# A change to a kernel

A Trainium2 kernel in raw Bass. Each change is traced through the code before it is run; then its result is given, and at the end why.

## The inputs

From the reference program:

~~~python
D_MODEL = 1024
BATCH = 1
SEQ = 512
DEPTH = 1
A_HEADS = 8
A_HEAD_DIM = 128
A_WIDTH = A_HEADS * A_HEAD_DIM
IDX_HEADS = 8
IDX_DIM = 64
TOPK_MAX = 256
Q_BLOCK = 64
B_HEADS = 8
B_KEY_DIM = 128
B_VAL_DIM = 128
B_QK_WIDTH = B_HEADS * B_KEY_DIM
B_V_WIDTH = B_HEADS * B_VAL_DIM
CONV_WIDTH = 4
CHUNK = 64
ROPE_THETA = 500000.0
ROPE_FRACTION = 4
EPS = 1e-6
SPLIT_SIZES = (A_WIDTH, A_WIDTH, A_WIDTH, A_WIDTH,
               IDX_HEADS * IDX_DIM, IDX_DIM, IDX_HEADS,
               B_QK_WIDTH, B_QK_WIDTH, B_V_WIDTH, B_V_WIDTH, B_HEADS, B_HEADS,
               D_MODEL, D_MODEL)
D_IN = 4 * A_WIDTH + IDX_HEADS * IDX_DIM + IDX_DIM + IDX_HEADS + 2 * B_QK_WIDTH + 2 * B_V_WIDTH + 2 * B_HEADS + 2 * D_MODEL
kernel_name = "hybrid_dsa_gdn_gated_merge_block"
_drawn_inputs = setup_inputs
def setup_inputs(seed: int = 0) -> dict:
    key = jax.random.key(seed)
    ks = jax.random.split(key, 20)
    nrm = jax.random.normal
    d = D_MODEL
    conv_ch = 2 * B_QK_WIDTH + B_V_WIDTH
    dt = jnp.exp(jax.random.uniform(ks[10], (DEPTH, B_HEADS), minval=np.log(1e-3), maxval=np.log(1e-1)))
    return {
        "x": nrm(ks[0], (BATCH, SEQ, d), jnp.float32),
        "c": nrm(ks[1], (BATCH, d), jnp.float32),
        "positions": (jnp.arange(SEQ, dtype=jnp.int32)[None, :]
                      + jax.random.randint(ks[2], (BATCH, 1), 0, 1024, dtype=jnp.int32)),
        "w_ada": nrm(ks[3], (DEPTH, d, 3 * d), jnp.float32) * (0.5 * d ** -0.5),
        "b_ada": nrm(ks[4], (DEPTH, 3 * d), jnp.float32) * 0.01,
        "pre_norm_gain": 1.0 + 0.05 * nrm(ks[5], (DEPTH, d), jnp.float32),
        "post_norm_gain": 1.0 + 0.05 * nrm(ks[6], (DEPTH, d), jnp.float32),
        "w_in": nrm(ks[7], (DEPTH, d, D_IN), jnp.float32) * d ** -0.5,
        "idx_k_ln_gain": 1.0 + 0.05 * nrm(ks[8], (DEPTH, IDX_DIM), jnp.float32),
        "idx_k_ln_bias": 0.02 * nrm(ks[9], (DEPTH, IDX_DIM), jnp.float32),
        "dn_conv_w": nrm(ks[11], (DEPTH, CONV_WIDTH, conv_ch), jnp.float32) * CONV_WIDTH ** -0.5,
        "dn_a_log": jnp.log(jax.random.uniform(ks[12], (DEPTH, B_HEADS), minval=1.0, maxval=16.0)),
        "dn_dt_bias": dt + jnp.log(-jnp.expm1(-dt)),
        "dn_norm_gain": 1.0 + 0.05 * nrm(ks[13], (DEPTH, B_VAL_DIM), jnp.float32),
        "w_a_out": nrm(ks[14], (DEPTH, A_WIDTH, d), jnp.float32) * A_WIDTH ** -0.5,
        "w_b_out": nrm(ks[15], (DEPTH, B_V_WIDTH, d), jnp.float32) * B_V_WIDTH ** -0.5,
        "w_o": nrm(ks[16], (DEPTH, d, d), jnp.float32) * d ** -0.5,
    }
def setup_inputs(seed=0):
    import zlib
    import numpy as np
    out = dict(_drawn_inputs(seed))
    spreads = {}
    factors = {'b_ada': 3.62, 'idx_k_ln_gain': 4.176, 'idx_k_ln_bias': 6.978, 'dn_norm_gain': 2.752}
    for name, (base, spread) in spreads.items():
        noise = np.random.default_rng([zlib.crc32(name.encode()), seed]).standard_normal(out[name].shape)
        drawn = base * np.exp(spread * noise) if base else spread * noise
        out[name] = __import__('jax').numpy.asarray(drawn.astype(out[name].dtype))
    for name, factor in factors.items():
        out[name] = (out[name] * factor).astype(out[name].dtype)
    return out
~~~

## The kernel

This version passes the check below. Parts that the changes do not touch are left out, as marked.

~~~python
from contextlib import ExitStack
import numpy as np
import concourse.bass as bass
from concourse import mybir
ALU = mybir.AluOpType
ACT = mybir.ActivationFunctionType
AX_X = mybir.AxisListType.X
F32 = mybir.dt.float32
F32R = mybir.dt.float32r
BF16 = mybir.dt.bfloat16
I32 = mybir.dt.int32
P = 128
D = 1024
S = 512
KT = D // P
NT = S // P
HEADS = 8
HD = 128
IDX_HEADS, IDX_DIM = 8, 64
TOPK = min(256, S // 4)
CONV = 4
THETA = 500000.0
EPS = 1e-6
AW = HEADS * HD
COL_AQ, COL_AK, COL_AV, COL_AZ = 0, AW, 2 * AW, 3 * AW
COL_IQ = 4 * AW
COL_IK = COL_IQ + IDX_HEADS * IDX_DIM
COL_BQ = COL_IK + IDX_DIM + IDX_HEADS
COL_BK, COL_BV, COL_BZ = COL_BQ + AW, COL_BQ + 2 * AW, COL_BQ + 3 * AW
COL_BETA = COL_BQ + 4 * AW
COL_GA = COL_BETA + 2 * HEADS
COL_GB = COL_GA + D
D_IN = COL_GB + D
N_SMALL = IDX_DIM + IDX_HEADS + 2 * HEADS
SM_IW, SM_BETA, SM_DECAY = IDX_DIM, IDX_DIM + IDX_HEADS, IDX_DIM + IDX_HEADS + HEADS
FILL = -1.0e38
TAKEN = -3.0e38
MASKED = -1.0e30
LEVELS = [1, 2, 4, 8, 16, 32, 64]
(C_ID, C_TRIU, C_LOW, C_TRIL, C_FILL, C_MASKED, C_ONES, C_NEG1LOW, C_NEG) = range(9)
N_CST = C_NEG + len(LEVELS)
R_CONV, R_GAIN, R_BADA, R_C = 0, CONV * 24, CONV * 24 + 8, CONV * 24 + 24
R2_LNG, R2_LNB, R2_NG = 0, 1, 2
U_SMALL, U_IQ, U_GATE, U_LOOP = 0, 1, 5, 13
Q_LOOP = 5
ITERS = 3 * 8
Q_OUT = Q_LOOP + 4 * ITERS
U_OUT = U_LOOP + 4 * ITERS
RING = 4
OUT_COLS = [0, 128, 384, 256, 512, 640, 896, 768]
ROUNDS = 16
# ... lines 52 to 74 left out
    def __init__(self, sem, steps, ahead=0):
        self.sem, self.steps, self.made, self.ahead = sem, list(steps), 0, ahead
        assert len(set(self.steps)) == len(self.steps)
    def at(self, step, h=0):
        return self.sem, (h + self.ahead) * len(self.steps) + (self.steps.index(step) + 1)
    def count_ahead(self, eng):
        eng.sem_inc(self.sem, self.ahead * len(self.steps))
    def inc(self, step):
        assert self.steps[self.made % len(self.steps)] == step, (step, self.steps[self.made % len(self.steps)])
        self.made += 1
        return self.sem, 1
def before_first(h):
    return isinstance(h, int) and h < 0
def build(nc, x, c, positions, w_ada, b_ada, pre_gain, post_gain, w_in, ln_gain, ln_bias, conv_w, a_log, dt_bias,
          norm_gain, w_a_out, w_b_out, w_o, cst_in, cols_in, out):
    with ExitStack() as ctx:
        program(nc, ctx, x, c, positions, w_ada, b_ada, pre_gain, post_gain, w_in, ln_gain, ln_bias, conv_w, a_log,
                dt_bias, norm_gain, w_a_out, w_b_out, w_o, cst_in, cols_in, out)
def program(nc, ctx, x, c, positions, w_ada, b_ada, pre_gain, post_gain, w_in, ln_gain, ln_bias, conv_w, a_log,
            dt_bias, norm_gain, w_a_out, w_b_out, w_o, cst_in, cols_in, out):
    cursor = [-(-nc.sbuf_base // 64) * 64]
    def place(name, shape, dt=F32, at=None):
        size = int(np.prod(shape[1:])) * (2 if dt == BF16 else 4)
        size = -(-size // 64) * 64
        if at is None:
            at = cursor[0]
            cursor[0] += size
        t = nc.alloc_sbuf_tensor_at(name, list(shape), dt, offset=at)
        ends[name] = at + size
        return t
# ... lines 105 to 115 left out
    gsc = place("gsc", [P, 10, NT, HEADS])
# ... lines 117 to 131 left out
    U = place("U", [P, 2, NT, P])
    vb = place("vb", [P, 2, NT, P])
    kd = place("kd", [P, 2, NT, P])
    intra = place("intra", [P, 2, NT, P])
    qe = place("qe", [P, 2, S])
    kbe = place("kbe", [P, 2, NT, P])
    zb_at = cursor[0]
    zb = place("zb", [P, 2, S])
    work0 = cursor[0]
    rows = place("rows", [P, 3, 3 + S + 1])
    y3 = place("y3", [P, 3, S])
    yy_at = cursor[0]
    yy = place("yy", [P, 2, NT, P])
    kn = place("kn", [P, NT, P])
    kT = place("kT", [P, S])
    E = place("E", [P, S])
    L = place("L", [P, NT, P])
    T = place("T", [P, NT, P])
    after_solve = cursor[0]
    zraw_at = cursor[0]
    zraw = place("zraw", [P, S])
    tz = place("tz", [P, S])
    wTn_at = cursor[0]
    wTn = place("wTn", [P, S])
    o_tok = place("o_tok", [P, NT, P])
    state = place("state", [P, P])
    vnew = place("vnew", [P, P])
# ... lines 159 to 165 left out
    sst = place("sst", [P, 2, 8])
# ... lines 167 to 169 left out
    cursor[0] = work0
# ... lines 171 to 176 left out
    cursor[0] = par0 + HEADS * S * 4
# ... lines 178 to 199 left out
    cursor[0] = par0
# ... lines 201 to 207 left out
    cursor[0] = yy_at
# ... lines 209 to 216 left out
    ps = ctx.enter_context(nc.psum_tensor("ps", [P, 8, S], F32))
    def bank(b):
        return ps[:, b, :]
    def tiles(ap):
        return ap.rearrange("p (i f) -> p i f", i=NT)
    ident, triu, ones = cst[:, C_ID, :], cst[:, C_TRIU, :], cst[:, C_ONES, :]
    def over_tiles(block):
        return cst[:, block:block + 1, :].to_broadcast([P, NT, P])
    G, GC, GL, BETA, EGC, EKD, EGL, BEGC, HBETA, TMP = range(10)
    def gh(slot, h, n=P):
        v = gsc[:, slot, :, bass.ds(h, 1)] if not isinstance(h, int) else gsc[:, slot, :, h:h + 1]
        return v.to_broadcast([P, NT, n]) if n > 1 else v
    def gcol(slot, h, i):
        return gsc[:, slot, i, bass.ds(h, 1)] if not isinstance(h, int) else gsc[:, slot, i, h:h + 1]
    def per_tile(ap, n=P):
        return ap.unsqueeze(2).to_broadcast([P, NT, n])
    def gflat(slot, h):
        return gh(slot, h, 1)
    def pcol_at(n, h):
        return pcol[:, 0, n + h:n + h + 1] if isinstance(h, int) else pcol[:, 0, bass.ds(h + n, 1)]
    def head_slot(buf, h):
        return buf[:, h, :]
    def blk(i):
        return slice(i * P, (i + 1) * P)
    def sem(name):
        return ctx.enter_context(nc.semaphore(name))
    def steps(name, names, ahead=0):
        return Steps(sem(name), names, ahead)
# ... lines 245 to 252 left out
    LV = LEVELS[1:]
# ... lines 254 to 266 left out
    idx_dve = steps("idx_dve", ["sm", "mu", "mus", "cent", "csq", "var", "iw", "z", "az", "kd0", "kd1", "beta", "sp1", "sp", "g"]
                    + [f"{a}{n}" for n in range(4) for a in ("sh", "ss")]
                    + ["kx", "ksh", "kss", "kcc", "kE", "kO", "gc", "dkd", "begc", "hbeta"] + [f"ad{n}" for n in range(4)]
                    + [f"s{hd}_{qt}" for hd in range(8) for qt in (1, 2, 3)]
                    + [f"{a}{qt}" for qt in (1, 2, 3) for a in ("tril", "fill")] + ["m0", "gb", "gp"])
# ... lines 272 to 276 left out
    solve_pe = steps("solve_pe", ["k", "q", "P", "v", "kn", "gram", "qk", "LT"]
                 + [f"{a}{s}" for s in LV for a in (("Z", "dU", "dT") if s < 64 else ("Z", "dU"))])
    solve_act = steps("solve_act", [f"k{i}" for i in range(NT)] + ["E"] + [f"q{i}" for i in range(NT)] + ["dec", "kT"])
    solve_dve = steps("solve_dve", ["kn", "y1", "yup", "ylo", "kbe", "kd", "vb", "L", "A", "T0", "T1", "U0", "U1"]
                  + [f"{a}{s}" for s in LV for a in (("Z", "U", "T") if s < 64 else ("Z", "U"))])
    solve_pool = steps("solve_pool", ["gbt", "msk", "rnk", "sbe", "skd", "mlow", "beta", "mup", "msq", "rnq", "qe"])
    scan_pe = steps("scan_pe", ["wT", "V0", "O0", "S0", "V1", "O1", "S1", "V2", "O2", "S2", "V3", "O3", "oT"], 1)
    scan_act = steps("scan_act", ["wTn", "o0", "o1", "o2", "o3", "so0", "so1", "so2", "so3"], 1)
    scan_dve = steps("scan_dve", ["vn0", "st0", "vn1", "st1", "vn2", "st2", "vn3", "on", "og"], 1)
    scan_pool = steps("scan_pool", ["r2", "ms", "ms2", "rs", "f"], 1)
    a_mask = steps("a_mask", ["m1", "m2", "m3"])
    a_act = steps("a_act", ["q", "k", "v", "z", "tanh"])
# ... lines 289 to 301 left out
    def passed(eng):
        eng.sem_inc(waits_passed, 1)
    def q_of(it, j):
        return Q_LOOP + 4 * it + j
    def raw_value(slot, round_):
        return (round_ + 1) * 16 + (16 if slot == 0 else 0)
# ... lines 308 to 327 left out
        def columns(w, col):
            return w.rearrange("(k p) n -> p k n", p=P)[:, :, bass.ds(col, P)]
# ... lines 330 to 346 left out
        def load(it, j, src):
            slot = (1 + j) % RING
            if isinstance(it, int) and it == 0:
                sp.wait_ge(*idx_pe.at(f"gate{4 + j}"))
            else:
                sp.wait_ge(lo_made, q_of(it, j) - RING + 1)
                passed(sp)
            sp.dma_start(raw[:, slot, :, :], src).then_inc(s_raw[slot], 16)
# ... lines 355 to 374 left out
    def _(pe):
        scan_pe.count_ahead(pe)
        def group(out_ap, terms):
            for n, (a, b) in enumerate(terms):
                mm = pe.matmul(out_ap, a, b, start=(n == 0), stop=(n == len(terms) - 1))
            return mm
        def project(q, slot, rhs_hi, rhs_lo, ks, m=P, bank_no=None, first_uses=0):
            out_ap = ps[0:m, bank_no, :]
            for k in ks:
                if k == 0:
                    pe.wait_ge(hi_made, q + 1)
                    pe.wait_ge(lo_made, q + 1)
                pe.matmul(out_ap, w_hi[:, slot, k, 0:m], rhs_hi(k), start=(k == 0), stop=False)
                pe.matmul(out_ap, w_hi[:, slot, k, 0:m], rhs_lo(k), start=False, stop=False)
                mm = pe.matmul(out_ap, w_lo[:, slot, k, 0:m], rhs_hi(k), start=False, stop=(k == KT - 1))
                if k == KT - 1:
                    mm.then_inc(unit_done, 1)
        def h_rhs(k):
            return h_hi[:, k, :]
        def hl_rhs(k):
            return h_lo[:, k, :]
        def ob_lo_rhs(k):
            return ob_lo[k // half][:, k % half, :]
        def part(it, rnd, rhs=(h_rhs, hl_rhs)):
            j, ks = rnd // 4, range(2 * (rnd % 4), 2 * (rnd % 4) + 2)
            b = (1 + j) % 2
            if rnd % 4 == 0:
                pe.wait_ge(bank_free[b], 2 * it + (Q_LOOP + j) // 2)
            project(q_of(it, j), (1 + j) % RING, rhs[0], rhs[1], ks, bank_no=b)
        EARLY = 4
# ... lines 405 to 408 left out
        def condition(ks):
            for k in ks:
                pe.wait_ge(s_ada[k], 16)
                for n in range(4):
                    mm = pe.matmul(bank(2 + n), cb[:, k, :], w_ada_sb[:, k, n * S:(n + 1) * S], start=(k == 0),
                                   stop=(k == KT - 1))
            return mm
# ... lines 416 to 418 left out
        XB = [0, 1, 6, 7]
# ... lines 420 to 428 left out
        def whole(q, m=P):
            if q >= 2:
                pe.wait_ge(bank_free[q % 2], q // 2)
            project(q, q % RING, h_rhs, hl_rhs, range(KT), m, q % 2)
# ... lines 433 to 469 left out
        def prepare(h, rnd):
            if rnd == 15:
                if before_first(h - 1):
                    pe.wait_ge(*idx_act.at("r7_3"))
                else:
                    pe.wait_ge(*solve_dve.at("T32", h - 1))
                for name, b, y in (("k", 5, 1), ("q", 4, 0)):
                    pe.wait_ge(*conv_dve.at(name + "s", h))
                    for i in range(NT):
                        mm = pe.transpose(ps[:, b, blk(i)], y3[:, y, blk(i)], ident)
                    mm.then_inc(*solve_pe.inc(name))
        def solve(h, par, rnd):
            if rnd == 0:
                pe.wait_ge(*solve_pool.at("gbt", h))
                for i in range(NT):
                    mm = pe.matmul(ps[:, 2, blk(i)], L[:, i, :], triu, start=True, stop=True)
                mm.then_inc(*solve_pe.inc("P"))
            elif rnd == 1:
                pe.wait_ge(*conv_dve.at("vs", h))
                if not before_first(h - 1):
                    pe.wait_ge(*solve_dve.at("U64", h - 1))
                for i in range(NT):
                    mm = pe.transpose(ps[:, 3, blk(i)], y3[:, 2, blk(i)], ident)
                mm.then_inc(*solve_pe.inc("v"))
                pe.wait_ge(*solve_dve.at("y1", h))
                pe.wait_ge(*solve_act.at("E", h))
                for i in range(NT):
                    mm = pe.transpose(ps[:, 2, blk(i)], kn[:, i, :], ident)
                mm.then_inc(*solve_pe.inc("kn"))
            elif rnd == 2:
                pe.wait_ge(*solve_act.at("kT", h))
                pe.wait_ge(*solve_dve.at("kd", h))
                for i in range(NT):
                    mm = pe.matmul(ps[:, 5, blk(i)], kT[:, blk(i)], kT[:, blk(i)], start=True, stop=True)
                mm.then_inc(*solve_pe.inc("gram"))
                for i in range(NT):
                    mm = pe.matmul(ps[:, 4, blk(i)], kT[:, blk(i)], y3[:, 0, blk(i)], start=True, stop=True)
                mm.then_inc(*solve_pe.inc("qk"))
            elif rnd == 3:
                pe.wait_ge(*solve_dve.at("L", h))
                pe.wait_ge(*solve_dve.at("vb", h))
                for i in range(NT):
                    mm = pe.transpose(ps[:, 3, blk(i)], L[:, i, :], ident)
                mm.then_inc(*solve_pe.inc("LT"))
            elif rnd % 2 == 0:
                s = LEVELS[rnd // 2 - 1]
                if s == 2:
                    pe.wait_ge(*solve_dve.at("A", h))
                    pe.wait_ge(*solve_dve.at("U1", h))
                else:
                    pe.wait_ge(*solve_dve.at(f"U{s // 2}", h))
                for i in range(NT):
                    mm = pe.matmul(ps[:, 2, blk(i)], L[:, i, :], U[:, par, i, :], start=True, stop=True)
                mm.then_inc(*solve_pe.inc(f"Z{s}"))
            if rnd % 2 == 1 and rnd >= 5:
                s = LEVELS[rnd // 2 - 1]
                pe.wait_ge(*solve_dve.at(f"Z{s}", h))
                pe.wait_ge(*solve_dve.at("T1" if s == 2 else f"T{s // 2}", h))
                for i in range(NT):
                    mm = pe.matmul(ps[:, 3, blk(i)], T[:, i, :], kn[:, i, :], start=True, stop=True)
                mm.then_inc(*solve_pe.inc(f"dU{s}"))
                if s < 64:
                    for i in range(NT):
                        mm = pe.matmul(ps[:, 4, blk(i)], kn[:, i, :], T[:, i, :], start=True, stop=True)
                    mm.then_inc(*solve_pe.inc(f"dT{s}"))
        def scan(h, par, rnd):
            if rnd == 0:
                pe.wait_ge(*solve_dve.at("U64", h))
                pe.wait_ge(*solve_dve.at("kbe", h))
                if before_first(h - 1):
                    pe.wait_ge(*idx_act.at("gate7"))
                else:
                    if not before_first(h - 1):
                        pe.wait_ge(*scan_dve.at("og", h - 1))
                for i in range(NT):
                    mm = pe.matmul(ps[:, 7, blk(i)], kbe[:, par, i, :], U[:, par, i, :], start=True, stop=True)
                mm.then_inc(*scan_pe.inc("wT"))
            elif 1 <= rnd <= 8 and rnd % 2 == 1:
                i = rnd // 2
                if i == 0:
                    if not before_first(h - 1):
                        pe.wait_ge(*scan_act.at("o3", h - 1))
                else:
                    pe.wait_ge(*scan_act.at(f"o{i - 1}", h))
                    pe.wait_ge(*scan_dve.at(f"st{i - 1}", h))
                mm = pe.matmul(ps[:, 6, 0:P], U[:, par, i, :], vb[:, par, i, :], start=True, stop=(i == 0))
                if i > 0:
                    if i == 1:
                        pe.wait_ge(*scan_act.at("wTn", h))
                    mm = pe.matmul(ps[:, 6, 0:P], wTn[:, blk(i)], state[:], start=False, stop=True)
                mm.then_inc(*scan_pe.inc(f"V{i}"))
            elif 1 <= rnd <= 8:
                i = rnd // 2 - 1
                pe.wait_ge(*scan_dve.at(f"vn{i}", h))
                if i == 0:
                    pe.wait_ge(*solve_pool.at("qe", h))
                    pe.wait_ge(*scan_act.at("wTn", h))
                if i > 0:
                    pe.matmul(ps[:, 6, P:2 * P], qe[:, par, blk(i)], state[:], start=True, stop=False)
                pe.matmul(ps[:, 6, P:2 * P], intra[:, par, i, :], vnew[:], start=(i == 0), stop=True).then_inc(
                    *scan_pe.inc(f"O{i}"))
                if i < NT - 1:
                    pe.matmul(ps[:, 7, 0:P], kd[:, par, i, :], vnew[:], start=True, stop=True).then_inc(
                        *scan_pe.inc(f"S{i}"))
            elif rnd == 12:
                pe.wait_ge(*scan_dve.at("on", h))
                for i in range(NT):
                    mm = pe.transpose(ps[:, 7, blk(i)], o_tok[:, i, :], ident)
                mm.then_inc(*scan_pe.inc("oT"))
        def attend(h, rnd):
            if rnd == 0:
# ... lines 581 to 610 left out
        for rnd in range(ROUNDS):
            prepare(0, rnd)
            part(0, rnd)
        for rnd in range(ROUNDS):
# ... lines 615 to 625 left out
        for rnd in range(ROUNDS):
# ... lines 627 to 629 left out
        for rnd in range(ROUNDS):
# ... lines 631 to 637 left out
        def mixed_part(it, rnd):
            j = rnd // 4
            if j >= 2 and rnd % 2 == 0 and isinstance(it, int):
                name, n = ("ob", "oa")[j - 2], rnd % 4 // 2
                pe.wait_ge(*parts_dve.at(f"{name}_lo{n}"))
            part(it, rnd, ((h_rhs, hl_rhs), (h_rhs, hl_rhs), (lambda k: ob_hi[:, k, :], ob_lo_rhs),
                           (lambda k: oa_hi[:, k, :], lambda k: oa_lo[:, k, :]))[j])
        for rnd in range(ROUNDS):
# ... lines 646 to 678 left out
    def _(act):
        scan_act.count_ahead(act)
        def split(q, slot, raw_at, n=P):
            act.wait_ge(s_raw[slot], raw_at)
            if isinstance(q, int) and q < RING:
                if q == 0:
                    act.wait_ge(*pro_act.at("cos"))
                    act.wait_ge(*pro_act.at("sinI"))
            else:
                act.wait_ge(unit_done, q - RING + 1)
            act.activation(w_hi[:, slot, :, 0:n], raw[:, slot, :, 0:n], ACT.Copy).then_inc(hi_made, 1)
        def split_ahead(it, rnd):
            if rnd % 4 == 1:
                j = rnd // 4 + 2
                slot = (1 + j) % RING
                split(q_of(it, j), slot, (it + (3 + (1 + j) // RING) + 1) * 16 + (16 if slot == 0 else 0))
        def arrived(it, j):
            act.wait_ge(unit_done, q_of(it, j) + 1)
        def proj_bank(j):
            return (1 + j) % 2
# ... lines 699 to 718 left out
        def take(q, out_ap, step, m=P):
            act.wait_ge(unit_done, q + 1)
            act.activation(out_ap, ps[0:m, q % 2, :], ACT.Copy).then_inc(*idx_act.inc(step))
        def freed(q, step):
            act.wait_ge(*idx_act.at(step))
            act.sem_inc(bank_free[q % 2], 1)
# ... lines 725 to 787 left out
            def tanh(name, j):
                act.wait_ge(*conv_dve.at(name + "3", h))
                if not before_first(h if name != "q" else h - 1):
                    act.wait_ge(*conv_dve.at("zs" if name == "q" else {"k": "qs", "v": "ks"}[name], h if name != "q" else h - 1))
                act.activation(tz[:], y3[:, j, :], ACT.Tanh, scale=0.5).then_inc(*conv_act.inc(f"tanh_{name}"))
# ... lines 793 to 810 left out
        def delta_z(h, rnd):
            if rnd == 1:
                unit(h, 3, "z")
                act.wait_ge(*conv_dve.at("vs", h))
                act.activation(tz[:], zraw[:], ACT.Tanh, scale=0.5).then_inc(*conv_act.inc("tanh_z"))
        def solve(h, par, rnd):
            if rnd == 0:
                act.wait_ge(*solve_pe.at("P", h))
                if not before_first(h - 1):
                    act.wait_ge(*solve_pool.at("qe", h - 1))
                act.activation(E[:], bank(2), ACT.Exp).then_inc(*solve_act.inc("E"))
                for i in range(NT):
                    act.activation(junk[:, (4 + i) * P:(5 + i) * P], ps[:, 4, blk(i)], ACT.Square,
                                   accum_out=st8[:, par, 4 + i:5 + i]).then_inc(*solve_act.inc(f"q{i}"))
                act.wait_ge(*solve_dve.at("ylo", h))
                act.activation(yy[:], yy[:], ACT.Exp).then_inc(*solve_act.inc("dec"))
            elif rnd == 1:
                act.wait_ge(*solve_pe.at("kn", h))
                act.activation(kT[:], bank(2), ACT.Copy).then_inc(*solve_act.inc("kT"))
        def scan(h, par, rnd):
            if rnd == 0:
                act.wait_ge(*scan_pe.at("wT", h))
                if not before_first(h - 1):
                    act.wait_ge(*scan_pe.at("V3", h - 1))
                act.activation(wTn[:], bank(7), ACT.Copy, scale=-1.0).then_inc(*scan_act.inc("wTn"))
            elif 1 <= rnd <= 8 and rnd % 2 == 0:
                i = rnd // 2 - 1
                act.wait_ge(*scan_pe.at(f"O{i}", h))
                if i == 0:
                    if not before_first(h - 1):
                        act.wait_ge(*scan_pe.at("oT", h - 1))
                act.activation(o_tok[:, i, :], ps[:, 6, P:2 * P], ACT.Copy).then_inc(*scan_act.inc(f"o{i}"))
            elif rnd == 9:
                act.wait_ge(*scan_act.at("o3", h))
                if not before_first(h - 1):
                    act.wait_ge(*scan_pool.at("f", h - 1))
                for i in range(NT):
                    act.activation(junk[:, (8 + i) * P:(9 + i) * P], o_tok[:, i, :], ACT.Square,
                                   accum_out=fo[:, 0, i:i + 1]).then_inc(*scan_act.inc(f"so{i}"))
        def attention_rows(h, rnd):
            targets = {4: (0, "q", qk[:, 0, :]), 8: (1, "k", qk[:, 1, :]), 12: (2, "v", vT[:]), 15: (3, "z", zraw[:])}
# ... lines 852 to 887 left out
        for rnd in range(ROUNDS):
            delta_rows(0, 0, rnd)
            split_ahead(0, rnd)
        for rnd in range(ROUNDS):
# ... lines 892 to 904 left out
        for rnd in range(ROUNDS):
# ... lines 906 to 910 left out
        for rnd in range(ROUNDS):
# ... lines 912 to 933 left out
        for rnd in range(ROUNDS):
# ... lines 935 to 958 left out
    def _(pool):
        scan_pool.count_ahead(pool)
        def split(q, slot, raw_at, n=P):
            pool.wait_ge(hi_made, q + 1)
            pool.tensor_tensor(w_lo[:, slot, :, 0:n], raw[:, slot, :, 0:n], w_hi[:, slot, :, 0:n].bitcast(F32),
                               ALU.subtract).then_inc(lo_made, 1)
        def split_ahead(it, rnd):
            if rnd % 4 == 1:
                j = rnd // 4 + 2
                split(q_of(it, j), (1 + j) % RING, None)
# ... lines 969 to 1005 left out
        split(5, 1, None)
        split(6, 2, None)
        def prepare(h, par, rnd):
            s1, s2 = sst[:, par, 0:4].unsqueeze(2), sst[:, par, 4:8].unsqueeze(2)
            rk = st8[:, par, 0:4]
            if rnd == 15:
                if before_first(h - 1):
                    pool.wait_ge(*idx_dve.at("gp"))
                else:
                    pool.wait_ge(*solve_pe.at("Z64", h - 1))
                pool.tensor_copy(L[:], gh(G, h)).then_inc(*solve_pool.inc("gbt"))
                pool.wait_ge(*solve_act.at("k3", h))
                pool.tensor_tensor(rk, rk, eps_k[:, 0:4], ALU.add).then_inc(*solve_pool.inc("msk"))
                pool.wait_ge(*solve_pool.at("msk", h))
                pool.tensor_tensor(rk, rk, nhalf[:, 0:4], ALU.pow).then_inc(*solve_pool.inc("rnk"))
                pool.wait_ge(*solve_pool.at("rnk", h))
                if not before_first(h - 1):
                    pool.wait_ge(*solve_dve.at("kd", h - 1))
                pool.tensor_tensor(s1, rk.unsqueeze(2), gflat(BEGC, h), ALU.mult).then_inc(*solve_pool.inc("sbe"))
                pool.tensor_tensor(s2, rk.unsqueeze(2), gflat(EKD, h), ALU.mult).then_inc(*solve_pool.inc("skd"))
        def solve(h, par, rnd):
            if rnd == 0:
                pool.wait_ge(*solve_act.at("dec", h))
                pool.tensor_tensor(yy[:, 0, :, :], yy[:, 0, :, :], over_tiles(C_LOW), ALU.mult).then_inc(
                    *solve_pool.inc("mlow"))
                pool.wait_ge(*solve_pool.at("mlow", h))
                pool.tensor_tensor(yy[:, 0, :, :], yy[:, 0, :, :], gh(BETA, h), ALU.mult).then_inc(
                    *solve_pool.inc("beta"))
                pool.tensor_tensor(yy[:, 1, :, :], yy[:, 1, :, :], over_tiles(C_TRIU), ALU.mult).then_inc(
                    *solve_pool.inc("mup"))
            elif rnd == 2:
                rq = st8[:, par, 4:8]
                pool.wait_ge(*solve_act.at("q3", h))
                pool.tensor_tensor(rq, rq, eps_k[:, 4:8], ALU.add).then_inc(*solve_pool.inc("msq"))
                pool.wait_ge(*solve_pool.at("msq", h))
                pool.tensor_tensor(rq, rq, nhalf[:, 4:8], ALU.pow).then_inc(*solve_pool.inc("rnq"))
                if not before_first(h - 2):
                    pool.wait_ge(*scan_pe.at("O3", h - 2))
                pool.tensor_tensor(qe[:, par, :], y3[:, 0, :], E[:], ALU.mult).then_inc(*solve_pool.inc("qe"))
        def scan(h, par, rnd):
            if rnd == 10:
                pool.wait_ge(*scan_act.at("so3", h))
                if not before_first(h - 1):
                    pool.wait_ge(*scan_dve.at("on", h - 1))
                pool.wait_ge(*solve_pool.at("rnq", h))
                rq = st8[:, par, 4:8]
                pool.tensor_tensor(fo[:, 1, :], rq, rq, ALU.mult).then_inc(*scan_pool.inc("r2"))
                pool.wait_ge(*scan_pool.at("r2", h))
                pool.tensor_tensor(fo[:, 1, :], fo[:, 1, :], fo[:, 0, :], ALU.mult).then_inc(*scan_pool.inc("ms"))
                pool.wait_ge(*scan_pool.at("ms", h))
                pool.tensor_tensor(fo[:, 1, :], fo[:, 1, :], eps_o[:], ALU.add).then_inc(
                    *scan_pool.inc("ms2"))
                pool.wait_ge(*scan_pool.at("ms2", h))
                pool.tensor_tensor(fo[:, 1, :], fo[:, 1, :], nhalf[:, 0:4], ALU.pow).then_inc(*scan_pool.inc("rs"))
                pool.wait_ge(*scan_pool.at("rs", h))
                pool.tensor_tensor(fo[:, 2, :], fo[:, 1, :], rq, ALU.mult).then_inc(*scan_pool.inc("f"))
        def rope(h, rnd):
            if rnd == 12:
                pool.wait_ge(*rope_dve.at("sh", h))
                pool.tensor_tensor(qk[0:32, :, :], qk[0:32, :, :], tab_cos[0:32, 0:1, :].to_broadcast([32, 2, S]),
                                   ALU.mult).then_inc(*rope_pool.inc("cc"))
        for rnd in range(ROUNDS):
            split_ahead(0, rnd)
            prepare(0, 0, rnd)
        for rnd in range(ROUNDS):
# ... lines 1071 to 1081 left out
        for rnd in range(ROUNDS):
# ... lines 1083 to 1086 left out
        for rnd in range(ROUNDS):
# ... lines 1088 to 1107 left out
    def _(dve):
# ... lines 1109 to 1205 left out
        dve.tensor_scalar(gsc[:, BETA, :, :], gsc[:, TMP, :, :], 0.5, 0.5, ALU.mult, ALU.add).then_inc(*idx_dve.inc("beta"))
# ... lines 1207 to 1234 left out
        dve.wait_ge(*idx_pe.at("gl"))
        dve.tensor_copy(gsc[:, GC:GL + 1, :, :].rearrange("p a i h -> p (a i h)"), ps[:, 4, 0:2 * NT * HEADS]).then_inc(
            *idx_dve.inc("gc"))
        dve.wait_ge(*idx_dve.at("gc"))
        dve.tensor_tensor(gsc[:, TMP, :, :], gsc[:, GL, :, :], gsc[:, GC, :, :], ALU.subtract).then_inc(*idx_dve.inc("dkd"))
        dve.wait_ge(*idx_act.at("egc"))
        dve.tensor_tensor(gsc[:, BEGC, :, :], gsc[:, BETA, :, :], gsc[:, EGC, :, :], ALU.mult).then_inc(
            *idx_dve.inc("begc"))
        dve.tensor_scalar(gsc[:, HBETA, :, :], gsc[:, BETA, :, :], 0.5, None, ALU.mult).then_inc(*idx_dve.inc("hbeta"))
        for n in range(4):
            dve.wait_ge(*idx_pool.at(f"cc{n}"))
# ... lines 1246 to 1273 left out
        def solve(h, par, rnd):
            if rnd == 0:
                dve.wait_ge(*solve_pe.at("k", h))
                dve.wait_ge(*solve_pool.at("rnk", h))
                if not before_first(h - 1):
                    dve.wait_ge(*solve_pe.at("dU64", h - 1))
                dve.tensor_tensor(kn[:], tiles(bank(5)), per_tile(st8[:, par, 0:4]), ALU.mult).then_inc(
                    *solve_dve.inc("kn"))
                dve.wait_ge(*solve_pe.at("P", h))
                dve.wait_ge(*solve_act.at("E", h))
                dve.tensor_tensor(yy[:, 0, :, :], tiles(bank(2)), gh(GC, h), ALU.subtract).then_inc(
                    *solve_dve.inc("y1"))
                dve.wait_ge(*solve_dve.at("y1", h))
                dve.tensor_scalar(yy[:, 1, :, :], yy[:, 0, :, :], 0.0, None, ALU.min).then_inc(*solve_dve.inc("yup"))
                dve.wait_ge(*solve_dve.at("yup", h))
                dve.tensor_scalar(yy[:, 0, :, :], yy[:, 0, :, :], 0.0, -1.0, ALU.max, ALU.mult).then_inc(
                    *solve_dve.inc("ylo"))
                if not before_first(h - 2):
                    dve.wait_ge(*scan_pe.at("O3", h - 2))
                dve.wait_ge(*solve_pool.at("skd", h))
                dve.tensor_tensor(kbe[:, par], tiles(bank(5)), per_tile(sst[:, par, 0:4]), ALU.mult).then_inc(
                    *solve_dve.inc("kbe"))
                dve.tensor_tensor(kd[:, par], tiles(bank(5)), per_tile(sst[:, par, 4:8]), ALU.mult).then_inc(
                    *solve_dve.inc("kd"))
            elif rnd == 1:
                dve.wait_ge(*solve_pe.at("v", h))
                dve.tensor_tensor(vb[:, par], tiles(bank(3)), gh(HBETA, h), ALU.mult).then_inc(*solve_dve.inc("vb"))
            elif rnd == 2:
                dve.wait_ge(*solve_pe.at("gram", h))
                dve.wait_ge(*solve_pool.at("beta", h))
                dve.tensor_tensor(L[:], tiles(bank(5)), yy[:, 0], ALU.mult).then_inc(*solve_dve.inc("L"))
                dve.wait_ge(*solve_pe.at("qk", h))
                dve.wait_ge(*solve_pool.at("mup", h))
                dve.tensor_tensor(intra[:, par], tiles(bank(4)), yy[:, 1], ALU.mult).then_inc(*solve_dve.inc("A"))
            elif rnd == 3:
                dve.wait_ge(*solve_dve.at("L", h))
                dve.tensor_tensor(T[:], L[:], over_tiles(C_NEG1LOW), ALU.mult).then_inc(*solve_dve.inc("T0"))
                dve.wait_ge(*solve_dve.at("T0", h))
                dve.tensor_tensor(T[:], T[:], over_tiles(C_ID), ALU.add).then_inc(*solve_dve.inc("T1"))
                dve.wait_ge(*solve_pe.at("LT", h))
                dve.tensor_tensor(U[:, par], tiles(bank(3)), over_tiles(C_NEG), ALU.mult).then_inc(*solve_dve.inc("U0"))
                dve.wait_ge(*solve_dve.at("U0", h))
                dve.tensor_tensor(U[:, par], U[:, par], over_tiles(C_ID), ALU.add).then_inc(*solve_dve.inc("U1"))
            elif rnd % 2 == 0 and rnd >= 4:
                s = LEVELS[rnd // 2 - 1]
                dve.wait_ge(*solve_pe.at(f"Z{s}", h))
                dve.tensor_tensor(kn[:], tiles(bank(2)), over_tiles(C_NEG + rnd // 2 - 1), ALU.mult).then_inc(
                    *solve_dve.inc(f"Z{s}"))
            elif rnd >= 5:
                s = LEVELS[rnd // 2 - 1]
                dve.wait_ge(*solve_pe.at(f"dU{s}", h))
                dve.tensor_tensor(U[:, par], U[:, par], tiles(bank(3)), ALU.add).then_inc(*solve_dve.inc(f"U{s}"))
                if s < 64:
                    dve.wait_ge(*solve_pe.at(f"dT{s}", h))
                    dve.tensor_tensor(T[:], T[:], tiles(bank(4)), ALU.add).then_inc(*solve_dve.inc(f"T{s}"))
        def scan(h, par, rnd):
            if 1 <= rnd <= 8 and rnd % 2 == 1:
                i = rnd // 2
                dve.wait_ge(*scan_pe.at(f"V{i}", h))
                dve.tensor_copy(vnew[:], ps[:, 6, 0:P]).then_inc(*scan_dve.inc(f"vn{i}"))
            elif 1 <= rnd <= 8 and rnd % 2 == 0 and rnd < 8:
                i = rnd // 2 - 1
                dve.wait_ge(*scan_pe.at(f"S{i}", h))
                if i == 0:
                    ins = dve.tensor_copy(state[:], ps[:, 7, 0:P])
                else:
                    dve.wait_ge(*scan_dve.at(f"st{i - 1}", h))
                    ins = dve.scalar_tensor_tensor(out=state[:], in0=state[:], scalar=gcol(EGL, h, i), in1=ps[:, 7, 0:P],
                                                   op0=ALU.mult, op1=ALU.add)
                ins.then_inc(*scan_dve.inc(f"st{i}"))
            elif rnd == 11:
                dve.wait_ge(*scan_pool.at("f", h))
                dve.scalar_tensor_tensor(out=o_tok[:], in0=o_tok[:], scalar=HD ** 0.5, in1=per_tile(fo[:, 2, :]),
                                         op0=ALU.mult, op1=ALU.mult).then_inc(*scan_dve.inc("on"))
            elif rnd == 13:
                dve.wait_ge(*scan_pe.at("oT", h))
                dve.scalar_tensor_tensor(out=head_slot(ob, h), in0=bank(7), scalar=small_cols[:, 44:45], in1=zb[:, par, :],
                                         op0=ALU.mult, op1=ALU.mult).then_inc(*scan_dve.inc("og"))
        def select(h, rnd):
            where = {2: (0, 0), 3: (0, 1), 4: (0, 2), 7: (1, 0), 11: (1, 1), 12: (1, 2)}
# ... lines 1354 to 1385 left out
        def gate_z(h, par, rnd):
            if rnd == 1:
                dve.wait_ge(*conv_act.at("tanh_z", h))
                if not before_first(h - 2):
                    dve.wait_ge(*scan_dve.at("og", h - 2))
                dve.scalar_tensor_tensor(out=zb[:, par, :], in0=tz[:], scalar=1.0, in1=zraw[:], op0=ALU.add,
                                         op1=ALU.mult).then_inc(*conv_dve.inc("zs"))
# ... lines 1393 to 1413 left out
        def attend(h, rnd):
# ... lines 1415 to 1435 left out
                    n = (qt + 1) * P
                    dve.tensor_scalar(prob[:, qt, 0:n], prob[:, qt, 0:n], amx[:, 3, qt:qt + 1], None, ALU.mult).then_inc(
                        *attend_dve.inc(f"p{qt}"))
            elif rnd == (13 if isinstance(h, int) and h == 0 else 8):
                dve.wait_ge(*attend_pe.at("pv", h))
                dve.wait_ge(*rope_dve.at("zs", h))
                if isinstance(h, int) and h == 0:
                    dve.wait_ge(*scan_dve.at("og", HEADS - 1))
                dve.scalar_tensor_tensor(out=head_slot(oa, h), in0=bank(3), scalar=0.5, in1=tz[:], op0=ALU.mult,
                                         op1=ALU.mult).then_inc(*attend_dve.inc("oa"))
        for rnd in range(ROUNDS):
            select(0, rnd)
            convolve(0, 0, rnd)
        for rnd in range(ROUNDS):
# ... lines 1450 to 1467 left out
        for rnd in range(ROUNDS):
# ... lines 1469 to 1472 left out
        for rnd in range(ROUNDS):
# ... lines 1474 to 1480 left out
        for rnd in range(10):
# ... lines 1482 to 1525 left out
NAMES = ["x", "c", "positions", "w_ada", "b_ada", "pre_norm_gain", "post_norm_gain", "w_in", "idx_k_ln_gain",
         "idx_k_ln_bias", "dn_conv_w", "dn_a_log", "dn_dt_bias", "dn_norm_gain", "w_a_out", "w_b_out", "w_o"]
def kernel(**inputs):
# ... lines 1529 to 1532 left out
    def add(name, a):
        a = np.ascontiguousarray(a)
        arrays[f"in_{name}"] = a
        args.append(nc.dram_tensor(f"in_{name}", a.shape, mybir.dt.from_np(a.dtype), kind="ExternalInput").ap())
    for name in NAMES:
        a = np.asarray(inputs[name])
        add(name, a if name in ("c", "positions") else a[0])
    for name, a in zip(("masks", "rotary"), constants()):
        add(name, a)
    args.append(nc.dram_tensor("out", (S, D), F32, kind="ExternalOutput").ap())
# ... lines 1543 to 1546 left out
~~~

## The check

Each version is built for the chip and then run in the instruction-level simulator with its race detector on. The run must end, and the outputs must be finite and agree with the reference within bounds. A version can fail by a data race, a semaphore race, a deadlock, NaN or inf, wrong values, a read of memory that it has not written, or a refusal by the build. The simulator fills memory that was never written with NaN and refuses most reads of bytes that still belong to an earlier tile.

## Change 1, to the kernel above

~~~diff
--- before.py
+++ after.py
@@ -134,7 +134,7 @@
     kd = place("kd", [P, 2, NT, P])
     intra = place("intra", [P, 2, NT, P])
     qe = place("qe", [P, 2, S])
-    kbe = place("kbe", [P, 2, NT, P])
+    kT = place("kT", [P, 2, S])
     zb_at = cursor[0]
     zb = place("zb", [P, 2, S])
     work0 = cursor[0]
@@ -143,7 +143,7 @@
     yy_at = cursor[0]
     yy = place("yy", [P, 2, NT, P])
     kn = place("kn", [P, NT, P])
-    kT = place("kT", [P, S])
+    resid = place("resid", [P, S])
     E = place("E", [P, S])
     L = place("L", [P, NT, P])
     T = place("T", [P, NT, P])
@@ -152,7 +152,7 @@
     zraw = place("zraw", [P, S])
     tz = place("tz", [P, S])
     wTn_at = cursor[0]
-    wTn = place("wTn", [P, S])
+    cursor[0] += S * 4
     o_tok = place("o_tok", [P, NT, P])
     state = place("state", [P, P])
     vnew = place("vnew", [P, P])
@@ -277,12 +277,12 @@
     solve_pe = steps("solve_pe", ["k", "q", "P", "v", "kn", "gram", "qk", "LT"]
                  + [f"{a}{s}" for s in LV for a in (("Z", "dU", "dT") if s < 64 else ("Z", "dU"))])
     solve_act = steps("solve_act", [f"k{i}" for i in range(NT)] + ["E"] + [f"q{i}" for i in range(NT)] + ["dec", "kT"])
-    solve_dve = steps("solve_dve", ["kn", "y1", "yup", "ylo", "kbe", "kd", "vb", "L", "A", "T0", "T1", "U0", "U1"]
+    solve_dve = steps("solve_dve", ["kn", "y1", "yup", "ylo", "kd", "vb", "L", "A", "T0", "T1", "U0", "U1"]
                   + [f"{a}{s}" for s in LV for a in (("Z", "U", "T") if s < 64 else ("Z", "U"))])
-    solve_pool = steps("solve_pool", ["gbt", "msk", "rnk", "sbe", "skd", "mlow", "beta", "mup", "msq", "rnq", "qe"])
-    scan_pe = steps("scan_pe", ["wT", "V0", "O0", "S0", "V1", "O1", "S1", "V2", "O2", "S2", "V3", "O3", "oT"], 1)
-    scan_act = steps("scan_act", ["wTn", "o0", "o1", "o2", "o3", "so0", "so1", "so2", "so3"], 1)
-    scan_dve = steps("scan_dve", ["vn0", "st0", "vn1", "st1", "vn2", "st2", "vn3", "on", "og"], 1)
+    solve_pool = steps("solve_pool", ["gbt", "msk", "rnk", "skd", "mlow", "beta", "mup", "msq", "rnq", "qe"])
+    scan_pe = steps("scan_pe", ["V0", "O0", "S0"] + [f"{a}{i}" for i in (1, 2, 3) for a in "KVOS" if (a, i) != ("S", 3)] + ["oT"], 1)
+    scan_act = steps("scan_act", ["o0", "o1", "o2", "o3", "so0", "so1", "so2", "so3"], 1)
+    scan_dve = steps("scan_dve", ["vn0", "st0"] + [f"{a}{i}" for i in (1, 2, 3) for a in ("re", "vn", "st") if (a, i) != ("st", 3)] + ["on", "og"], 1)
     scan_pool = steps("scan_pool", ["r2", "ms", "ms2", "rs", "f"], 1)
     a_mask = steps("a_mask", ["m1", "m2", "m3"])
     a_act = steps("a_act", ["q", "k", "v", "z", "tanh"])
@@ -500,10 +500,10 @@
                 pe.wait_ge(*solve_act.at("kT", h))
                 pe.wait_ge(*solve_dve.at("kd", h))
                 for i in range(NT):
-                    mm = pe.matmul(ps[:, 5, blk(i)], kT[:, blk(i)], kT[:, blk(i)], start=True, stop=True)
+                    mm = pe.matmul(ps[:, 5, blk(i)], kT[:, par, blk(i)], kT[:, par, blk(i)], start=True, stop=True)
                 mm.then_inc(*solve_pe.inc("gram"))
                 for i in range(NT):
-                    mm = pe.matmul(ps[:, 4, blk(i)], kT[:, blk(i)], y3[:, 0, blk(i)], start=True, stop=True)
+                    mm = pe.matmul(ps[:, 4, blk(i)], kT[:, par, blk(i)], y3[:, 0, blk(i)], start=True, stop=True)
                 mm.then_inc(*solve_pe.inc("qk"))
             elif rnd == 3:
                 pe.wait_ge(*solve_dve.at("L", h))
@@ -535,43 +535,37 @@
         def scan(h, par, rnd):
             if rnd == 0:
                 pe.wait_ge(*solve_dve.at("U64", h))
-                pe.wait_ge(*solve_dve.at("kbe", h))
                 if before_first(h - 1):
                     pe.wait_ge(*idx_act.at("gate7"))
                 else:
-                    if not before_first(h - 1):
-                        pe.wait_ge(*scan_dve.at("og", h - 1))
-                for i in range(NT):
-                    mm = pe.matmul(ps[:, 7, blk(i)], kbe[:, par, i, :], U[:, par, i, :], start=True, stop=True)
-                mm.then_inc(*scan_pe.inc("wT"))
-            elif 1 <= rnd <= 8 and rnd % 2 == 1:
-                i = rnd // 2
-                if i == 0:
-                    if not before_first(h - 1):
-                        pe.wait_ge(*scan_act.at("o3", h - 1))
-                else:
-                    pe.wait_ge(*scan_act.at(f"o{i - 1}", h))
-                    pe.wait_ge(*scan_dve.at(f"st{i - 1}", h))
-                mm = pe.matmul(ps[:, 6, 0:P], U[:, par, i, :], vb[:, par, i, :], start=True, stop=(i == 0))
-                if i > 0:
-                    if i == 1:
-                        pe.wait_ge(*scan_act.at("wTn", h))
-                    mm = pe.matmul(ps[:, 6, 0:P], wTn[:, blk(i)], state[:], start=False, stop=True)
-                mm.then_inc(*scan_pe.inc(f"V{i}"))
-            elif 1 <= rnd <= 8:
-                i = rnd // 2 - 1
+                    pe.wait_ge(*scan_dve.at("og", h - 1))
+                    pe.wait_ge(*scan_act.at("o3", h - 1))
+                pe.matmul(ps[:, 6, 0:P], U[:, par, 0, :], vb[:, par, 0, :], start=True, stop=True).then_inc(
+                    *scan_pe.inc("V0"))
+            elif rnd in (1, 4, 7, 10):
+                i = rnd // 3
                 pe.wait_ge(*scan_dve.at(f"vn{i}", h))
                 if i == 0:
                     pe.wait_ge(*solve_pool.at("qe", h))
-                    pe.wait_ge(*scan_act.at("wTn", h))
-                if i > 0:
+                else:
+                    pe.wait_ge(*scan_act.at(f"o{i - 1}", h))
                     pe.matmul(ps[:, 6, P:2 * P], qe[:, par, blk(i)], state[:], start=True, stop=False)
                 pe.matmul(ps[:, 6, P:2 * P], intra[:, par, i, :], vnew[:], start=(i == 0), stop=True).then_inc(
                     *scan_pe.inc(f"O{i}"))
                 if i < NT - 1:
                     pe.matmul(ps[:, 7, 0:P], kd[:, par, i, :], vnew[:], start=True, stop=True).then_inc(
                         *scan_pe.inc(f"S{i}"))
-            elif rnd == 12:
+            elif rnd in (2, 5, 8):
+                i = rnd // 3 + 1
+                pe.wait_ge(*scan_dve.at(f"st{i - 1}", h))
+                pe.matmul(ps[:, 7, P:2 * P], kT[:, par, blk(i)], state[:], start=True, stop=True).then_inc(
+                    *scan_pe.inc(f"K{i}"))
+            elif rnd in (3, 6, 9):
+                i = rnd // 3
+                pe.wait_ge(*scan_dve.at(f"re{i}", h))
+                pe.matmul(ps[:, 6, 0:P], U[:, par, i, :], resid[:, 0:P], start=True, stop=True).then_inc(
+                    *scan_pe.inc(f"V{i}"))
+            elif rnd == 14:
                 pe.wait_ge(*scan_dve.at("on", h))
                 for i in range(NT):
                     mm = pe.transpose(ps[:, 7, blk(i)], o_tok[:, i, :], ident)
@@ -826,21 +820,18 @@
                 act.activation(yy[:], yy[:], ACT.Exp).then_inc(*solve_act.inc("dec"))
             elif rnd == 1:
                 act.wait_ge(*solve_pe.at("kn", h))
-                act.activation(kT[:], bank(2), ACT.Copy).then_inc(*solve_act.inc("kT"))
+                if not before_first(h - 2):
+                    act.wait_ge(*scan_pe.at("K3", h - 2))
+                act.activation(kT[:, par, :], bank(2), ACT.Copy).then_inc(*solve_act.inc("kT"))
         def scan(h, par, rnd):
-            if rnd == 0:
-                act.wait_ge(*scan_pe.at("wT", h))
-                if not before_first(h - 1):
-                    act.wait_ge(*scan_pe.at("V3", h - 1))
-                act.activation(wTn[:], bank(7), ACT.Copy, scale=-1.0).then_inc(*scan_act.inc("wTn"))
-            elif 1 <= rnd <= 8 and rnd % 2 == 0:
-                i = rnd // 2 - 1
+            if rnd in (1, 4, 7, 10):
+                i = rnd // 3
                 act.wait_ge(*scan_pe.at(f"O{i}", h))
                 if i == 0:
                     if not before_first(h - 1):
                         act.wait_ge(*scan_pe.at("oT", h - 1))
                 act.activation(o_tok[:, i, :], ps[:, 6, P:2 * P], ACT.Copy).then_inc(*scan_act.inc(f"o{i}"))
-            elif rnd == 9:
+            elif rnd == 11:
                 act.wait_ge(*scan_act.at("o3", h))
                 if not before_first(h - 1):
                     act.wait_ge(*scan_pool.at("f", h - 1))
@@ -1006,7 +997,7 @@
         split(5, 1, None)
         split(6, 2, None)
         def prepare(h, par, rnd):
-            s1, s2 = sst[:, par, 0:4].unsqueeze(2), sst[:, par, 4:8].unsqueeze(2)
+            s2 = sst[:, par, 4:8].unsqueeze(2)
             rk = st8[:, par, 0:4]
             if rnd == 15:
                 if before_first(h - 1):
@@ -1021,7 +1012,6 @@
                 pool.wait_ge(*solve_pool.at("rnk", h))
                 if not before_first(h - 1):
                     pool.wait_ge(*solve_dve.at("kd", h - 1))
-                pool.tensor_tensor(s1, rk.unsqueeze(2), gflat(BEGC, h), ALU.mult).then_inc(*solve_pool.inc("sbe"))
                 pool.tensor_tensor(s2, rk.unsqueeze(2), gflat(EKD, h), ALU.mult).then_inc(*solve_pool.inc("skd"))
         def solve(h, par, rnd):
             if rnd == 0:
@@ -1043,7 +1033,7 @@
                     pool.wait_ge(*scan_pe.at("O3", h - 2))
                 pool.tensor_tensor(qe[:, par, :], y3[:, 0, :], E[:], ALU.mult).then_inc(*solve_pool.inc("qe"))
         def scan(h, par, rnd):
-            if rnd == 10:
+            if rnd == 12:
                 pool.wait_ge(*scan_act.at("so3", h))
                 if not before_first(h - 1):
                     pool.wait_ge(*scan_dve.at("on", h - 1))
@@ -1238,8 +1228,8 @@
         dve.wait_ge(*idx_dve.at("gc"))
         dve.tensor_tensor(gsc[:, TMP, :, :], gsc[:, GL, :, :], gsc[:, GC, :, :], ALU.subtract).then_inc(*idx_dve.inc("dkd"))
         dve.wait_ge(*idx_act.at("egc"))
-        dve.tensor_tensor(gsc[:, BEGC, :, :], gsc[:, BETA, :, :], gsc[:, EGC, :, :], ALU.mult).then_inc(
-            *idx_dve.inc("begc"))
+        dve.scalar_tensor_tensor(out=gsc[:, BEGC, :, :], in0=gsc[:, BETA, :, :], scalar=-1.0, in1=gsc[:, EGC, :, :],
+                                 op0=ALU.mult, op1=ALU.mult).then_inc(*idx_dve.inc("begc"))
         dve.tensor_scalar(gsc[:, HBETA, :, :], gsc[:, BETA, :, :], 0.5, None, ALU.mult).then_inc(*idx_dve.inc("hbeta"))
         for n in range(4):
             dve.wait_ge(*idx_pool.at(f"cc{n}"))
@@ -1291,8 +1281,6 @@
                 if not before_first(h - 2):
                     dve.wait_ge(*scan_pe.at("O3", h - 2))
                 dve.wait_ge(*solve_pool.at("skd", h))
-                dve.tensor_tensor(kbe[:, par], tiles(bank(5)), per_tile(sst[:, par, 0:4]), ALU.mult).then_inc(
-                    *solve_dve.inc("kbe"))
                 dve.tensor_tensor(kd[:, par], tiles(bank(5)), per_tile(sst[:, par, 4:8]), ALU.mult).then_inc(
                     *solve_dve.inc("kd"))
             elif rnd == 1:
@@ -1327,12 +1315,17 @@
                     dve.wait_ge(*solve_pe.at(f"dT{s}", h))
                     dve.tensor_tensor(T[:], T[:], tiles(bank(4)), ALU.add).then_inc(*solve_dve.inc(f"T{s}"))
         def scan(h, par, rnd):
-            if 1 <= rnd <= 8 and rnd % 2 == 1:
-                i = rnd // 2
+            if rnd in (0, 3, 6, 9):
+                i = rnd // 3
                 dve.wait_ge(*scan_pe.at(f"V{i}", h))
                 dve.tensor_copy(vnew[:], ps[:, 6, 0:P]).then_inc(*scan_dve.inc(f"vn{i}"))
-            elif 1 <= rnd <= 8 and rnd % 2 == 0 and rnd < 8:
-                i = rnd // 2 - 1
+            elif rnd in (2, 5, 8):
+                i = rnd // 3 + 1
+                dve.wait_ge(*scan_pe.at(f"K{i}", h))
+                dve.scalar_tensor_tensor(out=resid[:, 0:P], in0=ps[:, 7, P:2 * P], scalar=gcol(BEGC, h, i), in1=vb[:, par, i, :],
+                                         op0=ALU.mult, op1=ALU.add).then_inc(*scan_dve.inc(f"re{i}"))
+            elif rnd in (1, 4, 7):
+                i = rnd // 3
                 dve.wait_ge(*scan_pe.at(f"S{i}", h))
                 if i == 0:
                     ins = dve.tensor_copy(state[:], ps[:, 7, 0:P])
@@ -1341,11 +1334,11 @@
                     ins = dve.scalar_tensor_tensor(out=state[:], in0=state[:], scalar=gcol(EGL, h, i), in1=ps[:, 7, 0:P],
                                                    op0=ALU.mult, op1=ALU.add)
                 ins.then_inc(*scan_dve.inc(f"st{i}"))
-            elif rnd == 11:
+            elif rnd == 13:
                 dve.wait_ge(*scan_pool.at("f", h))
                 dve.scalar_tensor_tensor(out=o_tok[:], in0=o_tok[:], scalar=HD ** 0.5, in1=per_tile(fo[:, 2, :]),
                                          op0=ALU.mult, op1=ALU.mult).then_inc(*scan_dve.inc("on"))
-            elif rnd == 13:
+            elif rnd == 14:
                 dve.wait_ge(*scan_pe.at("oT", h))
                 dve.scalar_tensor_tensor(out=head_slot(ob, h), in0=bank(7), scalar=small_cols[:, 44:45], in1=zb[:, par, :],
                                          op0=ALU.mult, op1=ALU.mult).then_inc(*scan_dve.inc("og"))
~~~

### Trace

1. The diff in order.
 - Layout: `kbe` [P,2,NT,P] becomes `kT` [P,2,S]. The old `kT` place becomes `resid` [P,S]. `wTn` becomes a gap of S*4 = 2048 bytes.
 - Steps lists: `solve_dve` loses `kbe`; `solve_pool` loses `sbe`; `scan_pe` loses `wT` and gains K1..K3; `scan_act` loses `wTn`; `scan_dve` gains re1..re3.
 - PE solve: `gram` and `qk` index `kT` by `par`.
 - PE scan: new rounds, banks 6 and 7, `o{i-1}` wait moved, oT from round 12 to 14.
 - ACT: `kT` gains a K3(h-2) wait; o copies at 1, 4, 7, 10; squares at 11.
 - Pool: `sbe` removed; scan block from 10 to 12.
 - DVE: BEGC negated; `kbe` write removed; vn at 0, 3, 6, 9; st at 1, 4, 7; re at 2, 5, 8; `on` from 11 to 13; `og` from 13 to 14.

2. Layout sizes. `kbe` was 2*4*128*4 = 4096 bytes and the new `kT` is 2*512*4 = 4096. `resid` takes 2048 for 2048, and the gap is 2048 for 2048. No later address moves.

3. Is the algebra the same? Before: V = U^T vb - (kbe^T U)^T state, with kbe = k*rk*BETA*EGC. Now `resid` = (kT^T state) * (-BETA*EGC) + vb, then V = U^T resid. `kT` is the transpose of `kn` = k*rk, taken into bank 2 and copied before Z2 overwrites that bank. Its matmul gives [token, value] with contraction over the key dimension. The per-token scalar `gcol(BEGC, h, i)` is [P,1]. The values agree. The DVE operation reads one PSUM tensor and one SBUF tensor, which is legal.

4. Do the counters follow program order? PE: V0 (0), O0 S0 (1), K1 (2), V1 (3), O1 S1 (4), K2 (5), V2 (6), O2 S2 (7), K3 (8), V3 (9), O3 (10), oT (14). The list has 3 + 11 + 1 = 15 names in that order. DVE: vn0, st0, re1, vn1, st1, re2, vn2, st2, re3, vn3, on, og, which is 12 names and matches. The ACT list has 8 names and matches. The asserts in `inc` hold for these blocks.

5. Reuse of `kT`. The copy for h writes parity h%2, whose last reader is K3(h-2), and `act.wait_ge(*scan_pe.at("K3", h - 2))` covers it. Gram and qk of h-2 precede K3(h-2) on PE, where the Trainium skill (TensorE page) says matmuls complete in program order. The removed `kbe` write takes no wait with it: O3(h-2) and `skd` still stand before `kd`.

6. Reuse of `resid`, `vnew`, `state`. re2 waits K2, which PE issues after V1, the reader of re1's value. re1(h+1) follows vn3(h), which waited V3(h). vn1 waits V1, later on PE than O0 and S0. st1 waits S1, later than the O1 read of `state`, and st1 also waits st0. The K matmul waits st{i-1}, and the following O{i} is behind it. All closed within the scan.

7. Bank 7. K1 writes columns 128..255 after st0 has read S0. S1 follows V1, which waited re1, so the DVE read of K1 is over. K2 waits st1. V0(h+1) waits `og` of h, which covers the oT read. Closed.

8. Bank 6. ACT reads O{i-1} from columns 128..255. Before, V{i} waited `o{i-1}`. Now V1 waits only `re1`, and `scan_act.at("o0")` is first waited at O1 in round 4. Is V1's write ordered after the ACT copy? The chain st0, K1, re1 has no ACT step. The Trainium skill (PSUM page) says two engines on one bank and quadrant collide at disjoint columns too. In the steady loop PE `solve` round 2 waits `kT(h+1)`, an ACT instruction of round 1, and this may stand behind o0. For V2 (PE round 6) against o1 (ACT round 4) no printed wait gives an order, but convolve and attend are partly left out and might give a transitive one. A real exposure, possible rather than proven on every schedule.

9. `resid` sits between `yy_at` and `after_solve`, while the removed `wTn` sat beyond `after_solve`. Buffers are overlaid from `cursor[0] = yy_at` in lines left out. Whether one of them is written while the last scan runs cannot be read. Left open.

10. Moved rounds across engines. For head h, DVE round 1 waits S0 (PE 1); PE 2 waits st0 (DVE 1); DVE 2 waits K1 (PE 2); PE 3 waits re1 (DVE 2); DVE 3 waits V1 (PE 3). The last trip: PE 9 waits re3 (DVE 8), PE 10 waits vn3 (DVE 9), ACT 11, Pool 12, DVE 13 `on`, PE 14 oT, DVE 14 `og`. No cycle inside the scan.

11. Who else waits on a moved step? The DVE function `attend`, unchanged, has `elif rnd == (13 if isinstance(h, int) and h == 0 else 8):` and, for h == 0, `dve.wait_ge(*scan_dve.at("og", HEADS - 1))` before writing `oa`. That is a DVE wait on a DVE step. The value is (7+1)*12 + 12 = 108, reached only by the increment of `og` of head 7. Before, `og` was issued in round 13 of `scan`, so a wait in round 13 of the same loop could be met if scan ran first in the round.

12. Do scan(7) and attend(0) share a 16-round loop? The call lines are left out. The special case delays head 0's `oa` from round 8 to exactly 13, the old round of `og`. If scan(7) had finished in an earlier loop, round 8 would already have sufficed for this head. The printed structure therefore indicates the same loop.

13. Run that loop: DVE round 13 does `on` of head 7, leaving `scan_dve` at 96 + 11 = 107. `attend(0, 13)` then waits for 108. The increment to 108 belongs to `og` in round 14, behind that wait on the same in-order queue. PE can still issue oT after `on`, but no other engine increments `scan_dve`. DVE stays at 107 for ever, and every engine needing later DVE steps stops.

14. Weighing. The algebra, counters and buffer reuse hold. The self-wait of DVE on `og` of head 7 does not depend on timing, only on the shared loop that the constant 13 indicates. The bank 6 overlap is the next fault and would come earlier if the detector finds it unordered, but unseen waits could order it. The forecast is a deadlock, with a PSUM race as the alternative.

Verdict before the run: it deadlocks (chance of passing: 7 in 100).

### Result

The version failed with a data race.

~~~text
PsumBankConflict: PSUM bank conflict (core 0): PE WRITE(ps) and the earlier Activation READ(ps) both use PSUM bank 6, partitions 0-31, and nothing orders them: the earlier instruction is Activation instruction #125 and engine PE is only synchronized with Activation instructions through #123.
Prior Instruction I-3645 : ACT Activation wait:S[scan_pe]>=R[Activation_tmp_3642] out=[dt.float32@o_tok_85_set+128:[[512, 128], [1, 128]]] in=[dt.float32@ps_set+3200:[[4096, 128], [1, 128]], 0, 1, 0] func=ActivationFunctionType.Copy  update:S[scan_act]++1
Current Instruction I-1316 :  PE Matmult wait:S[scan_dve]>=R[PE_tmp_1313] out=[dt.float32@ps_set+3072:[[4096, 128], [1, 128]]] in=[dt.float32@resid_79_set:[[512, 128], [1, 128]], dt.float32@U_68_set+256:[[1024, 128], [1, 128]]] start_tensor_calc=True stop_tensor_calc=True tile_size=(128, 128) tile_position=(0, 0)  update:S[scan_pe]++1
~~~

## Trying a fix

Step 8 found it: `o1` reads bank 6 at ps+3200 (Activation #125) while V2 (U+256) writes ps+3072; PE knows Activation only through #123. Moving the `o{i - 1}` wait behind V{i} caused it. The likely fault of steps 11 to 13 is mended too, and the place of `resid` that step 9 left open is changed.

~~~diff
--- before.py
+++ after.py
@@ -144,5 +144,5 @@
     yy = place("yy", [P, 2, NT, P])
     kn = place("kn", [P, NT, P])
-    resid = place("resid", [P, S])
+    cursor[0] += S * 4
     E = place("E", [P, S])
     L = place("L", [P, NT, P])
@@ -153,5 +153,5 @@
     tz = place("tz", [P, S])
     wTn_at = cursor[0]
-    cursor[0] += S * 4
+    resid = place("resid", [P, S])
     o_tok = place("o_tok", [P, NT, P])
     state = place("state", [P, P])
@@ -549,5 +549,4 @@
                     pe.wait_ge(*solve_pool.at("qe", h))
                 else:
-                    pe.wait_ge(*scan_act.at(f"o{i - 1}", h))
                     pe.matmul(ps[:, 6, P:2 * P], qe[:, par, blk(i)], state[:], start=True, stop=False)
                 pe.matmul(ps[:, 6, P:2 * P], intra[:, par, i, :], vnew[:], start=(i == 0), stop=True).then_inc(
@@ -563,8 +562,9 @@
             elif rnd in (3, 6, 9):
                 i = rnd // 3
+                pe.wait_ge(*scan_act.at(f"o{i - 1}", h))
                 pe.wait_ge(*scan_dve.at(f"re{i}", h))
                 pe.matmul(ps[:, 6, 0:P], U[:, par, i, :], resid[:, 0:P], start=True, stop=True).then_inc(
                     *scan_pe.inc(f"V{i}"))
-            elif rnd == 14:
+            elif rnd == 12:
                 pe.wait_ge(*scan_dve.at("on", h))
                 for i in range(NT):
@@ -832,5 +832,5 @@
                         act.wait_ge(*scan_pe.at("oT", h - 1))
                 act.activation(o_tok[:, i, :], ps[:, 6, P:2 * P], ACT.Copy).then_inc(*scan_act.inc(f"o{i}"))
-            elif rnd == 11:
+            if rnd == 10:
                 act.wait_ge(*scan_act.at("o3", h))
                 if not before_first(h - 1):
@@ -1034,5 +1034,5 @@
                 pool.tensor_tensor(qe[:, par, :], y3[:, 0, :], E[:], ALU.mult).then_inc(*solve_pool.inc("qe"))
         def scan(h, par, rnd):
-            if rnd == 12:
+            if rnd == 11:
                 pool.wait_ge(*scan_act.at("so3", h))
                 if not before_first(h - 1):
@@ -1335,9 +1335,9 @@
                                                    op0=ALU.mult, op1=ALU.add)
                 ins.then_inc(*scan_dve.inc(f"st{i}"))
-            elif rnd == 13:
+            elif rnd == 11:
                 dve.wait_ge(*scan_pool.at("f", h))
                 dve.scalar_tensor_tensor(out=o_tok[:], in0=o_tok[:], scalar=HD ** 0.5, in1=per_tile(fo[:, 2, :]),
                                          op0=ALU.mult, op1=ALU.mult).then_inc(*scan_dve.inc("on"))
-            elif rnd == 14:
+            elif rnd == 13:
                 dve.wait_ge(*scan_pe.at("oT", h))
                 dve.scalar_tensor_tensor(out=head_slot(ob, h), in0=bank(7), scalar=small_cols[:, 44:45], in1=zb[:, par, :],
~~~

V{i} now waits `o{i - 1}`, which also covers O{i}. The tail runs Activation 10, Pool 11, DVE 11, PE 12, DVE 13, so `og` returns to round 13, where `attend` waited for it before. `resid` takes the 2048 bytes that `wTn` held through each scan; the total stays, and every step list keeps its order. Left-out overlays and the order of calls within a round remain the risk. A pass is likelier than not. Chance of passing: 72 in 100.

The patched version passed the check.

The run confirms that `o{i - 1}` before V{i} cures the bank 6 fault; it was not run on a chip. O{i} inherits the order, so no superfluous wait is added. The moves of `resid` and of the tail rounds guess at left-out lines, and no run tested them alone. They give up the change's later tail rounds and its old address for `resid`; the recurrence with `kT` and `resid` stays.

## Why change 1 failed

Two engines must be kept apart per PSUM bank and quadrant, disjoint columns included; the message and the Trainium skill (PSUM page) both rest on this. Before the change, the `o{i - 1}` wait ahead of V{i} protected these lines. That page measured a TensorE write against a ScalarE read raising `PSUM_COLLISION`. A chip would be harmed whenever ACT lags far enough for the two to overlap. No chip run shows it here.

The trace in hindsight. Step 8 found the exact pair, V2 in PE round 6 against o1 in ACT round 4, then called it "possible rather than proven on every schedule", and step 14 ranked it below the deadlock. The checker needs no unlucky schedule, only a missing order. The pair has parity 0, so its head comes before head 7, where the deadlock would stand. Unseen waits were counted as a counterweight without evidence; the message shows that none closes the gap.

The fault of steps 11 to 13 is likely but was never run: the race stopped the failing version first, and the patched version takes `og` back to round 13. Step 12's shared loop remains an inference from the constant 13. No run shows a fault at the place of `resid` that step 9 left open.

To carry over. When a wait that guards a PSUM bank is moved to a later matmul, check every PE write to that bank and quadrant between the old place and the new one, other columns included, against the reader the wait named; another wait may already order it. Rank an unordered pair by when the checker meets it, not by how likely the overlap is.
